# A change to a kernel

A Trainium2 kernel in Tile for eight cores. Each change is traced through the code before it is run; then its result is given, and at the end why.

## The inputs

From the reference program:

~~~python
D_MODEL = 1024
BATCH = 1
SEQ = 1024
DEPTH = 1
GRID_W = 64
CTX_LEN = 256
N_MIXERS = 2
N_MOD = 6
NORM_EPS = 1e-6
NA_HEADS = 16
NA_HEAD_DIM = D_MODEL // NA_HEADS
NA_WIN_H = 8
NA_WIN_W = 16
HY_FILTER_WIDTH = 64
HY_EMB_DIM = 33
HY_BANDS = (HY_EMB_DIM - 1) // 2
HY_SHORT_WIDTH = 3
HY_DECAY_TARGET = 1e-2
HY_SHORT_DECAY_PCT = 0.3
HY_LONG_DECAY_PCT = 1.5
D_FF = 2816
FFN_CONV_WIDTH = 3
kernel_name = 'hybrid_na_hyena_diffusion_block'
~~~

The reference program's inputs, by name, type and shape, before any split over the cores:

~~~text
x: bfloat16 [1, 1024, 1024]
c: bfloat16 [1, 1024]
ctx: bfloat16 [1, 256, 1024]
c_ctx: bfloat16 [1024]
l0_w_mod: bfloat16 [1024, 6144]
l0_b_mod: bfloat16 [6144]
l0_norm1: bfloat16 [1024]
l0_norm2: bfloat16 [1024]
l0_na_w_qkv: bfloat16 [1024, 3072]
l0_na_q_gain: bfloat16 [64]
l0_na_k_gain: bfloat16 [64]
l0_na_rpb: bfloat16 [16, 15, 31]
l0_na_w_o: bfloat16 [1024, 1024]
l0_ffn_w_up: bfloat16 [1024, 5632]
l0_ffn_conv_w: bfloat16 [3, 2816]
l0_ffn_conv_b: bfloat16 [2816]
l0_ffn_w_down: bfloat16 [2816, 1024]
l1_w_mod: bfloat16 [1024, 6144]
l1_b_mod: bfloat16 [6144]
l1_norm1: bfloat16 [1024]
l1_norm2: bfloat16 [1024]
l1_hy_w_in: bfloat16 [1024, 3072]
l1_hy_b_in: bfloat16 [3072]
l1_hy_short_w: bfloat16 [3, 3072]
l1_hy_short_b: bfloat16 [3072]
l1_hy_f_w1: bfloat16 [33, 64]
l1_hy_f_b1: bfloat16 [64]
l1_hy_f_w2: bfloat16 [64, 64]
l1_hy_f_b2: bfloat16 [64]
l1_hy_f_w3: bfloat16 [64, 64]
l1_hy_f_b3: bfloat16 [64]
l1_hy_f_wout: bfloat16 [64, 2048]
l1_hy_f_freq: bfloat16 [64]
l1_hy_d_bias: bfloat16 [1024]
l1_hy_w_out: bfloat16 [1024, 1024]
l1_hy_b_out: bfloat16 [1024]
l1_ffn_w_up: bfloat16 [1024, 5632]
l1_ffn_conv_w: bfloat16 [3, 2816]
l1_ffn_conv_b: bfloat16 [2816]
l1_ffn_w_down: bfloat16 [2816, 1024]
~~~

## The kernel

This version passes the check below. Parts that the changes do not touch are left out, as marked.

~~~python
import numpy as np
import ml_dtypes
from concourse import act_sets, mybir
import concourse.bass as bass
F32 = mybir.dt.float32
BF = mybir.dt.bfloat16
H16 = mybir.dt.float16
ALU = mybir.AluOpType
AF = mybir.ActivationFunctionType
AX = mybir.AxisListType
ET = mybir.EngineType
G8 = [list(range(8))]
CORES = ("core_a", "core_b", "hbm")
D = 1024
KC0 = [0, 8, 24, 40]
NKC = [23, 31, 31, 24]
KR0 = [0, 4]
NKR = [11, 12]
MSK = {0: 0, 1: 1, 2: 1, 3: 2}
NEG = 1.0e30
EPS = 1e-6
def input_shard_spec():
    return {
        "c": (None, CORES),
        "c_ctx": (CORES,),
        "l0_w_mod": (CORES, None),
        "l0_na_rpb": (CORES, None, None),
        "l0_ffn_conv_w": (None, CORES),
        "l0_ffn_conv_b": (CORES,),
    }
def _masks():
    m = np.zeros((128, 6, 12 * 31), np.float32)
    for g in range(2):
# ... lines 34 to 41 stand in the diff
                kc = KC0[j] + np.arange(nc_)
                ok = ((kr >= r0) & (kr < r0 + 8))[:, None] & ((kc >= c0) & (kc < c0 + 16))[None, :]
                m[p, g * 3 + q3, : nk * nc_] = np.where(ok, 0.0, NEG).reshape(-1)
    return m.astype(ml_dtypes.bfloat16)
def kernel(tc, ins, outs):
    nc = tc.nc
    import contextlib
    with contextlib.ExitStack() as es:
        cp = es.enter_context(tc.tile_pool(name="const", bufs=1))
        wp = es.enter_context(tc.tile_pool(name="work", bufs=2))
        pp = es.enter_context(tc.tile_pool(name="psum", bufs=2, space=bass.MemoryType.PSUM))
        def T(shape, dt, name, tag=None):
            return cp.tile(shape, dt, name=name, tag=tag or name)
        es.enter_context(tc.manual_schedule(engines={ET.PE, ET.Activation, ET.DVE, ET.SP}))
        def mm_tile():
            return pp.tile([128, 512], F32, tag="mm", name="mm")
        def tp_tile():
            return pp.tile([128, 1024], H16, tag="tp", name="tp")
        def s_tile():
            return pp.tile([128, 1024], F32, tag="S", name="S")
        DEP = mybir.DependencyInfo(mybir.DependencyClass.Sync, mybir.DependencyReason.DATA)
# ... lines 63 to 122 stand in the diff
                for h in range(2):
# ... lines 124 to 166 stand in the diff
        cvr = T([4, 352], BF, "cvr")
        nc.sync.dma_start(out=cvr[0:3, :], in_=ins["l0_ffn_conv_w"][:, :])
        nc.sync.dma_start(out=cvr[3:4, :], in_=ins["l0_ffn_conv_b"][:].unsqueeze(0))
# ... lines 170 to 200 stand in the diff
        nc.vector.tensor_copy(vecT[:], vps2[:, 0:32])
# ... lines 202 to 207 stand in the diff
        nc.vector.tensor_reduce(m1s[:].rearrange("p k c -> p (k c)"), m1all[:].rearrange("p r f -> p f r"), AX.X, ALU.add)
# ... lines 209 to 333 stand in the diff
        nc.vector.tensor_tensor(qkg[:], gT32[:, 0:1], gT32[:, 1:2], ALU.mult)
# ... lines 335 to 357 stand in the diff
        m2s = T([128, 32], F32, "m2s")
        b2T = T([128, 32], F32, "b2T")
        md = {}
        def mod2():
            mps = mm_tile()
            for ch in range(32):
                nc.tensor.matmul(mps[:, ch:ch + 1], wm2[:, ch * 128:(ch + 1) * 128], sc[:, 0:1], start=True, stop=True)
            md["m2"] = nc.vector.tensor_copy(m2[:], mps[:, 0:32])
            with tc.collective(replica_groups=G8, shared_outs=[m2all[:]], sems=1) as cc:
                (rs,) = cc.sems
                n = cc.remote_dma_broadcast_einops(m2all[:], m2[:], remote_sem=rs, repeat="R p f -> S p R f")
                cc.wait_inc(rs, n, acquire=[m2all[:]])
        def mod2_b():
            tpb = pp.tile([128, 1024], BF, tag="tp", name="tpb")
            nc.tensor.transpose(tpb[:, 0:32], b2[:], identb[0:32, 0:32])
            nc.vector.tensor_copy(b2T[:], tpb[:, 0:32])
            nc.vector.tensor_reduce(m2s[:], m2all[:].rearrange("p r f -> p f r"), AX.X, ALU.add)
            nc.vector.tensor_tensor(m2s[:], m2s[:], b2T[:], ALU.add)
# ... lines 376 to 383 stand in the diff
            for k in range(8):
                nc.tensor.transpose(tpb[:, k * 128:(k + 1) * 128], xo[:, k * 128:(k + 1) * 128], identb[:])
            nc.vector.tensor_copy(xoT[:], tpb[:].rearrange("p (k r) -> p k r", k=8))
        wo = T([128, 8, D], BF, "wo", "wo")
        wup = T([128, 8, 2, 352], BF, "wup")
        wdA = T([128, 3, 3, D], BF, "wdA", "big1")
        wdB = T([128, 3, 3, D], BF, "wdB")
        wdC = T([128, 3, D], BF, "wdC", "wqkv")
        wdD = T([128, 3, D], BF, "wdD", "wdD")
        wdn = [wdB[:, 0], wdB[:, 1], wdB[:, 2], wdD[:], wdA[:, 0], wdA[:, 1], wdA[:, 2], wdC[:]]
        def load_wo():
            for i in range(4):
                after(nc.sync.dma_start(out=wo[:, 2 * i:2 * i + 2, :], in_=ins["l0_na_w_o"].rearrange("(k p) f -> p k f", p=128)[:, 2 * i:2 * i + 2, :]), md["m2"])
        def load_wup():
# ... lines 398 to 404 stand in the diff
        kT3 = kT[:, 0:1024].rearrange("p (r c) -> p r c", c=64)
        oTs = [T([128, 8, 64], H16, f"oTs{g}") for g in range(2)]
        oTr = [T([128, 8, 64], H16, f"oTr{g}") for g in range(2)]
        units = [(g, j, h) for g in range(2) for j in range(4) for h in range(2)]
        st = {}
        def geo(u):
            g, j, h = units[u]
            nr, ncl = NKR[g], NKC[j]
            n = 256 + nr * ncl
            nb0 = min(nr, 256 // ncl)
            off = 256 - nb0 * ncl
            chunks = [(0, 128), (128, 128)]
            for i in range(3):
                chunks.append((256 + 4 * i * ncl, min(4, nr - 4 * i) * ncl))
            return g, j, h, nr, ncl, n, nb0, off, chunks
        def at_s(p):
            Ss = [s_tile(), s_tile()]
            for piece in range(3):
                for hh in range(2):
# ... lines 424 to 430 stand in the diff
                        nc.tensor.matmul(S[:, off + 256:512], lhs, kT3[hp, KR0[g]:KR0[g] + nb0, KC0[j]:KC0[j] + ncl], start=True, stop=True)
                    elif nr > nb0:
                        nc.tensor.matmul(S[:, 512:512 + (nr - nb0) * ncl], lhs, kT3[hp, KR0[g] + nb0:KR0[g] + nr, KC0[j]:KC0[j] + ncl], start=True, stop=True)
            for hh in range(2):
                u = 2 * p + hh
                g, j, h, nr, ncl, n, nb0, off, chunks = geo(u)
                sb = wp.tile([128, 640], F32, tag="sb", name="sb", bufs=2)
                mx = wp.tile([128, 1], F32, tag="mx", name="mx", bufs=4)
                nc.vector.tensor_tensor_reduce(sb[:, 0:n], Ss[hh][:, off:off + n], Bt[g, MSK[j], h][:], 1.0, 3.0e38, ALU.add, ALU.min, mx[:])
                P = Pst[u % 4]
                st["exp", u] = nc.scalar.activation(P[:, 0:n], sb[:, 0:n], AF.Exp, bias=mx[:, 0:1], scale=-1.0)
                st[u] = P
        def at_t(u):
            g, j, h, nr, ncl, n, nb0, off, chunks = geo(u)
            P = st[u]
            tp = tp_tile()
            for ci, (c0, w) in enumerate(chunks):
                nc.tensor.transpose(tp[:, ci * 128:(ci + 1) * 128], P[:, c0:c0 + 128], ident)
            PT = wp.tile([128, 640], H16, tag="PT", name="PT", bufs=4)
            if u % 4 == 3:
                nc.scalar.copy(PT[:], tp[:, 0:640])
            else:
                nc.vector.tensor_copy(PT[:], tp[:, 0:640])
            st[u] = PT
        def at_v(u):
            g, j, h, nr, ncl, n, nb0, off, chunks = geo(u)
            PT = st[u]
            if h == 0:
                st["o", g, j] = mm_tile()
            ops = st["o", g, j]
            o = ops[:, h * 65:(h + 1) * 65]
            for ci, (c0, w) in enumerate(chunks):
                rhs = vctx[:, ci, h, :] if ci < 2 else V2[0:w, KR0[g] // 4 + ci - 2, j, h * 65:(h + 1) * 65]
                nc.tensor.matmul(o, PT[0:w, ci * 128:(ci + 1) * 128], rhs, start=(ci == 0), stop=(ci == 4))
            if h == 1:
                o3 = ops[:, 0:130].rearrange("p (h d) -> p h d", h=2)
                rc = wp.tile([128, 2, 1], F32, tag="rc", name="rc")
                nc.vector.reciprocal(rc[:], o3[:, :, 64:65])
                on = wp.tile([128, 2, 64], H16, tag="on", name="on")
                nc.vector.tensor_tensor(on[:], o3[:, :, 0:64], rc[:].broadcast_to([128, 2, 64]), ALU.mult)
                st["on", g, j] = on
# ... lines 472 to 478 stand in the diff
                (rs,) = cc.sems
                n = cc.remote_dma_broadcast_einops(oTr[g][:], oTs[g][:], remote_sem=rs, rearrange="R P S F -> S P R F")
                cc.wait_inc(rs, n, acquire=[oTr[g][:]])
        x1T = [T([128, 8, 64], F32, f"x1T{g}") for g in range(2)]
        h2 = [T([128, 8, 64], H16, f"h2_{g}") for g in range(2)]
        h2t = T([128, 2, 8, 512], H16, "h2t", "xin")
        h2all = [h2t[:, g] for g in range(2)]
        def oproj_a(g, half):
            if half == 0:
                st["sq", g] = wp.tile([128, 8, 64], BF, tag="w2", name="sq2", bufs=4)
                st["xA", g] = wp.tile([128, 8, 64], F32, tag="w2", name="x1A", bufs=4)
            ps3 = mm_tile()[:, 0:256].rearrange("p (j r) -> p j r", j=4)
            x1 = x1T[g]
            hs = slice(4 * half, 4 * half + 4)
            for j in range(4):
                for s in range(8):
                    jj = 4 * half + j
                    nc.tensor.matmul(ps3[:, j, :], wo[:, s, jj * 128:(jj + 1) * 128], oTr[g][:, s, :], start=(s == 0), stop=(s == 7))
            for j in range(4):
                jj = 4 * half + j
                nc.vector.scalar_tensor_tensor(x1[:, jj, :], ps3[:, j, :], G1[:, jj:jj + 1], xoT[:, jj, g * 64:(g + 1) * 64], ALU.mult, ALU.add)
            nc.scalar.activation(st["sq", g][:, hs, :], x1[:, hs, :], AF.Square)
            nc.gpsimd.tensor_tensor(st["xA", g][:, hs, :], x1[:, hs, :], A2[:, hs].unsqueeze(2).broadcast_to([128, 4, 64]), ALU.mult)
        def oproj_b(g):
            pn = st["pn", g] = mm_tile()
            for j in range(8):
                nc.tensor.matmul(pn[0:64, 0:1], st["sq", g][:, j, :], ones[:], start=(j == 0), stop=(j == 7))
            r2 = st["r2", g] = wp.tile([64, 1], F32, tag="r2", name="r2")
            nc.vector.tensor_scalar(r2[:], pn[0:64, 0:1], 1.0 / D, EPS, ALU.mult, ALU.add)
            nc.gpsimd.tensor_tensor(r2[:], r2[:], mhalf[0:64, 0:1], ALU.pow)
        def oproj_c(g):
            pn = st["pn", g]
            nc.tensor.matmul(pn[:, 64:128], st["r2", g][:, 0:1].broadcast_to([64, 128]), identf[:], start=True, stop=True)
            xr = wp.tile([128, 8, 64], F32, tag="w2", name="xr", bufs=4)
            nc.vector.tensor_tensor(xr[:], st["xA", g][:], pn[:, 64:128].unsqueeze(1).broadcast_to([128, 8, 64]), ALU.mult)
            nc.vector.tensor_tensor(h2[g][:], xr[:], SH2.unsqueeze(2).broadcast_to([128, 8, 64]), ALU.add)
            with tc.collective(replica_groups=G8, shared_outs=[h2all[g]], sems=1) as cc:
                (rs,) = cc.sems
                n = cc.remote_dma_broadcast_einops(h2all[g], h2[g][:].rearrange("p k r -> p (k r)"), remote_sem=rs, repeat="R p f -> S p R f")
                cc.wait_inc(rs, n, acquire=[h2all[g]])
        gT = [T([128, 3, 512], BF, f"gT{g}", ("mk", "gT1")[g]) for g in range(2)]
        gTr = [T([128, 8, 3, 64], BF, f"gTr{g}", f"wm{g + 1}") for g in range(2)]
# ... lines 521 to 528 left out
        def up_mm(g, t, i):
            hv = h2all[g].rearrange("p s (k r) -> p s k r", k=8)
            n = 128 if t < 2 else 96
            if i == 1:
                st["up", t] = s_tile()
            o = st["up", t][0:n, 512 * (1 - i):512 * (2 - i)]
            for k in range(8):
                nc.tensor.matmul(o, wup[:, k, i, t * 128:t * 128 + n], hv[:, :, k, :], start=(k == 0), stop=(k == 7))
        def up_ev(g, t):
            n = 128 if t < 2 else 96
            ps = st["up", t]
            pg, pa = ps[0:n, 0:512], ps[0:n, 512:1024]
            tt = wp.tile([128, 512], F32, tag="w2", name="tt", bufs=4)
            tv = tt[0:n, :]
            first = nc.scalar.activation(tv, pg, AF.Identity, bias=CB[0:n, t:t + 1], scale=CW[0:n, t, 1:2])
            nc.vector.scalar_tensor_tensor(tv[:, 1:512], pg[:, 0:511], CW[0:n, t, 0:1], tv[:, 1:512], ALU.mult, ALU.add)
            nc.vector.scalar_tensor_tensor(tv[:, 0:511], pg[:, 1:512], CW[0:n, t, 2:3], tv[:, 0:511], ALU.mult, ALU.add)
# ... lines 546 to 549 left out
            else:
                nc.vector.scalar_tensor_tensor(tv[:, 0:1], edge[0:n, t, 2:3], CW[0:n, t, 0:1], tv[:, 0:1], ALU.mult, ALU.add)
            ge = wp.tile([128, 512], F32, tag="w2", name="ge", bufs=4)
            nc.scalar.activation(ge[0:n, :], tv, AF.Gelu)
            m = 511 if g == 0 else 512
            nc.vector.tensor_tensor(gT[g][0:n, t, 0:m], pa[:, 0:m], ge[0:n, 0:m], ALU.mult)
            return first
        def up_edge():
            hv = h2all[1].rearrange("p s (k r) -> p s k r", k=8)
            pe = mm_tile()
            for t in range(3):
                n = 128 if t < 2 else 96
                for k in range(8):
                    nc.tensor.matmul(pe[0:n, t:t + 1], wup[:, k, 1, t * 128:t * 128 + n], hv[:, 0, k, 0:1], start=(k == 0), stop=(k == 7))
            nc.vector.tensor_copy(edge[:, 0:2, 3], pe[:, 0:2])
            nc.vector.tensor_copy(edge[0:96, 2, 3:4], pe[0:96, 2:3])
            e = wp.tile([128, 3], F32, tag="e", name="e")
            nc.vector.tensor_tensor(e[:], edge[:, :, 3], CW[:, :, 2], ALU.mult)
            nc.vector.tensor_tensor(e[:], e[:], edge[:, :, 0], ALU.add)
            e2 = wp.tile([128, 3], F32, tag="e2", name="e2")
            nc.scalar.activation(e2[:], e[:], AF.Gelu)
            nc.vector.tensor_tensor(gT[0][:, :, 511], e2[:], edge[:, :, 1], ALU.mult)
        def exchange_g(g):
            with tc.collective(replica_groups=G8, shared_outs=[gTr[g][:]], sems=1) as cc:
                (rs,) = cc.sems
                n = cc.remote_dma_broadcast_einops(gTr[g][:], gT[g][:].rearrange("p t (s f) -> p t s f", s=8), remote_sem=rs,
                                                   rearrange="R P t S F -> S P R t F")
                cc.wait_inc(rs, n, acquire=[gTr[g][:]])
        fin = [T([64, D], BF, f"fin{g}", ("xo", "Tall")[g]) for g in range(2)]
        finr = [T([64, 8, D], BF, f"finr{g}", ("wo", "xin")[g]) for g in range(2)]
        def down(g, parts):
            for j0, nj in parts:
                ps = mm_tile()
                ps3 = ps[:, 0:nj * 64].rearrange("p (j r) -> p j r", j=nj)
# ... lines 584 to 592 left out
                ob = wp.tile([128, nj, 64], BF, tag="w2", name="ob", bufs=4)
                for j in range(nj):
                    jj = j0 + j
                    nc.vector.scalar_tensor_tensor(ob[:, j, :], ps3[:, j, :], G2[:, jj:jj + 1], x1T[g][:, jj, :], ALU.mult, ALU.add)
# ... lines 597 to 599 left out
        def finish():
            if not pend:
                return
            g, j0, nj, ob = pend.pop()
            w = nj * 128
            tp = pp.tile([64, 1024], BF, tag="tp", name="tpo")
            for j in range(nj):
                nc.tensor.transpose(tp[:, j * 128:(j + 1) * 128], ob[:, j, :], identb[:])
            c0 = j0 * 128
            fs = fin[g][:, c0:c0 + w]
            nc.vector.tensor_copy(fs, tp[:, 0:w])
            ff = finr[g][:].rearrange("p s d -> p (s d)")[:, finpos[g]:finpos[g] + 8 * w]
            finpos[g] += 8 * w
            fr = ff.rearrange("p (s d) -> p s d", s=8)
            with tc.collective(replica_groups=G8, shared_outs=[fr], sems=1) as cc:
                (rs,) = cc.sems
                n = cc.remote_dma_broadcast_einops(fr, fs, remote_sem=rs, repeat="R p f -> S p R f")
                cc.wait_inc(rs, n, acquire=[fr])
            nc.sync.dma_start(out=outs[0][0, g * 512:(g + 1) * 512, c0:c0 + w].rearrange("(s p) d -> p s d", p=64), in_=fr)
        NP = len(units) // 2
        def attn_step(i):
            if i < NP:
                at_s(i)
            if 0 <= i - 1 < NP:
                at_t(2 * i - 2)
                at_t(2 * i - 1)
            if 0 <= i - 2 < NP:
                at_v(2 * i - 4)
                at_v(2 * i - 3)
            if 0 <= i - 3 < NP:
# ... lines 630 to 660 stand in the diff
                oproj_a(0, 0)
            if i == 8:
                oproj_a(0, 1)
            if i == 9:
                oproj_b(0)
                oproj_c(0)
        exchange_o(1)
        wps = s_tile()
        for i in range(16):
            nc.tensor.matmul(wps[:, 0:256], ident, idf[:], start=True, stop=True)
        nc.scalar.activation(warm[:], warm[:], AF.Gelu)
        oproj_a(1, 0)
        oproj_a(1, 1)
        up_mm(0, 0, 1)
        up_mm(0, 0, 0)
        oproj_b(1)
        f0 = up_ev(0, 0)
        up_mm(0, 1, 1)
        oproj_c(1)
        up_mm(0, 1, 0)
        for s in range(3, 6):
            load_wdn(s, f0)
        up_ev(0, 1)
        up(0, 2)
        up_edge()
        exchange_g(0)
        f1 = up(1, 0)
        for s in range(6, 8):
# ... lines 689 to 695 left out
~~~

## The check

Each version is built for the chip and then run in the instruction-level simulator with its race detector on. The run must end, and the outputs must be finite and agree with the reference within bounds. A version can fail by a data race, a semaphore race, a deadlock, NaN or inf, wrong values, a read of memory that it has not written, or a refusal by the build. The simulator fills memory that was never written with NaN and refuses most reads of bytes that still belong to an earlier tile. Tile gives a tile its slot at its first write; tiles of one tag take their slots in the order in which the code first writes them, while other ready work may be reordered; a deadlock over slots is found when the kernel is built.

## Change 1, to the kernel above

~~~diff
--- before.py
+++ after.py
@@ -34,8 +34,8 @@
         for q3, j in ((0, 0), (1, 1), (2, 3)):
             nk, nc_ = NKR[g], NKC[j]
             for p in range(128):
-                qr = 8 * g + 7 - p // 16
-                qc = 16 * j + 15 - p % 16
+                qr = 8 * g + p // 16
+                qc = 16 * j + p % 16
                 r0 = min(max(qr - 4, 0), 8)
                 c0 = min(max(qc - 8, 0), 48)
                 kr = KR0[g] + np.arange(nk)
@@ -63,60 +63,69 @@
         def after(inst, other):
             tc.add_manual_dep(inst.ins, other.ins.name, DEP, reason="prefetch order")
         craw = T([128, 2], BF, "craw")
-        nc.sync.dma_start(out=craw[:, 0:1], in_=ins["c"][0].unsqueeze(1))
+        nc.scalar.dma_start(out=craw[:, 0:1], in_=ins["c"][0].unsqueeze(1))
         nc.scalar.dma_start(out=craw[:, 1:2], in_=ins["c_ctx"][:].unsqueeze(1))
+        wm1 = T([128, 2048], BF, "wm1", "wm1")
+        nc.scalar.dma_start(out=wm1[:], in_=ins["l0_w_mod"][:, 0:2048])
+        pid = nc.sync.partition_id()
+        xo = T([128, D], BF, "xo")
+        for hf in range(2):
+            nc.sync.dma_start(out=xo[hf * 64:(hf + 1) * 64, :], in_=ins["x"][0, bass.ds(pid * 64 + hf * 512, 64), :])
+        idf_d = nc.inline_tensor(np.concatenate([np.eye(128), np.eye(128)[::-1]], axis=1).astype(np.float16), name="ident_h")
+        idf = T([128, 256], H16, "idf")
+        nc.sync.dma_start(out=idf[:], in_=idf_d[:])
+        ident, flip = idf[:, 0:128], idf[:, 128:256]
+        xc = T([32, D], BF, "xc")
+        nc.sync.dma_start(out=xc[:], in_=ins["ctx"][0, bass.ds(pid * 32, 32), :])
+        wqkv = T([128, 8, 384], BF, "wqkv", "wqkv")
+        wq_src = ins["l0_na_w_qkv"].rearrange("(k p) f -> p k f", p=128)
+        def load_w(i):
+            return nc.sync.dma_start(out=wqkv[:, :, i * 128:(i + 1) * 128], in_=wq_src[:, :, bass.ds(pid * 128 + i * 1024, 128)])
+        load_w(1)
         identb_d = nc.inline_tensor(np.eye(128).astype(ml_dtypes.bfloat16), name="ident_b")
         identb = T([128, 128], BF, "identb")
-        nc.scalar.dma_start(out=identb[:], in_=identb_d[:])
-        wm1 = T([128, 2048], BF, "wm1", "wm1")
-        nc.sync.dma_start(out=wm1[:], in_=ins["l0_w_mod"][:, 0:2048])
+        nc.sync.dma_start(out=identb[:], in_=identb_d[:])
         vec = T([32, 128], BF, "vec")
         nc.sync.dma_start(out=vec[0:16, :], in_=ins["l0_b_mod"][0:2048].rearrange("(a b) -> a b", b=128))
         nc.sync.dma_start(out=vec[16:24, :], in_=ins["l0_norm1"][:].rearrange("(a b) -> a b", b=128))
         nc.sync.dma_start(out=vec[24:32, :], in_=ins["l0_norm2"][:].rearrange("(a b) -> a b", b=128))
-        xin = T([128, 10, D], BF, "xin", "xin")
-        xsrc = ins["x"][0].rearrange("(t p) d -> p t d", p=128)
-        def load_x(t):
-            return nc.sync.dma_start(out=xin[:, t:t + 2, :], in_=xsrc[:, t:t + 2, :])
-        load_x(0)
-        idf_d = nc.inline_tensor(np.concatenate([np.eye(128), np.eye(128)[::-1]], axis=1).astype(np.float16), name="ident_h")
-        idf = T([128, 256], H16, "idf")
-        nc.sync.dma_start(out=idf[:], in_=idf_d[:])
-        ident, flip = idf[:, 0:128], idf[:, 128:256]
         zt = T([1, 1240], BF, "zt")
         nc.gpsimd.memset(zt[:], 0.0)
         NPAD = 155
         tab = nc.dram_tensor("rpb_tab", [1, 1240], BF)
         nc.sync.dma_start(out=zt[0:1, NPAD:NPAD + 930], in_=ins["l0_na_rpb"].rearrange("h a b -> (h a b)").unsqueeze(0))
-        pid = nc.sync.partition_id()
-        wqkv = T([128, 8, 384], BF, "wqkv", "wqkv")
-        wq_src = ins["l0_na_w_qkv"].rearrange("(k p) f -> p k f", p=128)
-        def load_w(i):
-            return nc.sync.dma_start(out=wqkv[:, :, i * 128:(i + 1) * 128], in_=wq_src[:, :, bass.ds(pid * 128 + i * 1024, 128)])
         wz = T([128, 512], BF, "wz", "wdD")
         nc.gpsimd.memset(wz[:], 0.0)
         wps = s_tile()
         def fill(n):
             for i in range(n):
                 nc.tensor.matmul(wps[:, 0:512], wz[:, 0:128], wz[:], start=True, stop=True)
-        fill(5)
-        Pst = [T([128, 640], H16, f"P{i}") for i in range(4)]
-        for i in range(4):
-            nc.gpsimd.memset(Pst[i][:], 0.0)
+        fill(3)
         warm = T([128, 1], F32, "warm")
         nc.vector.memset(warm[:], 1.0)
         nc.scalar.add_instruction(mybir.InstLoadActFuncSet(name=nc.get_next_instruction_name(), act_func_set_id=[a.name for a in act_sets.SETS].index("natural_log_exp_and_others"), engine=ET.Activation, ins=[], outs=[]))
         nc.scalar.activation(warm[:], warm[:], AF.Ln)
         ones = T([128, 1], BF, "ones")
         nc.vector.memset(ones[:], 1.0)
+        blk = T([128, 128], BF, "blk")
+        nc.vector.memset(blk[:], 0.0)
+        for h in range(2):
+            nc.vector.memset(blk[64 * h:64 * h + 64, 64 * h:64 * h + 64], 1.0)
         mhalf = T([128, 1], F32, "mhalf")
         nc.vector.memset(mhalf[:], -0.5)
         epsc = T([128, 1], F32, "epsc")
         nc.vector.memset(epsc[:], EPS)
-        vsb = T([128, 8, 2, 65], H16, "vsb")
-        nc.vector.memset(vsb[:, :, :, 64:65], 1.0)
+        gT32 = T([128, 14], F32, "gT32")
+        nc.vector.memset(gT32[:], 0.0)
         vctx = T([128, 2, 2, 65], H16, "vctx")
         nc.vector.memset(vctx[:, :, :, 64:65], 1.0)
+        V2 = T([128, 4, 4, 130], H16, "V2")
+        nc.gpsimd.memset(V2[:], 1.0)
+        VW = T([128, 2, 4, 256], H16, "VW")
+        nc.gpsimd.memset(VW[:], 0.0)
+        Pst = [T([128, 640], H16, f"P{i}") for i in range(4)]
+        for i in range(4):
+            nc.gpsimd.memset(Pst[i][:], 0.0)
         Bt = {}
         for g in range(2):
             for q3, j in ((0, 0), (1, 1), (2, 3)):
@@ -124,43 +133,63 @@
                     Bt[g, q3, h] = T([128, 256 + NKR[g] * NKC[j]], BF, f"B{g}{q3}{h}")
                     nc.gpsimd.memset(Bt[g, q3, h][:, 0:256], 0.0)
         def rsqrt(out, in_, n):
-            nc.scalar.activation(out, in_, AF.Ln, bias=epsc[:, 0:1], scale=1.0 / n)
+            nc.scalar.activation(out, in_, AF.Ln, bias=epsc[0:out.shape[0], 0:1], scale=1.0 / n)
             nc.scalar.activation(out, out, AF.Exp, scale=-0.5)
+        ss = T([128, 2], F32, "ss")
+        rstd = T([128, 2], F32, "rstd")
         ce = T([128, 2], F32, "ce")
         nc.scalar.activation(ce[:], craw[:], AF.Exp, scale=-1.0)
         nc.vector.tensor_scalar(ce[:], ce[:], 1.0, None, ALU.add)
         nc.vector.reciprocal(ce[:], ce[:])
         sc = T([128, 2], H16, "sc")
         nc.vector.tensor_tensor(sc[:], craw[:], ce[:], ALU.mult)
+        junk = wp.tile([128, D], BF, tag="w2", name="junk", bufs=4)
+        nc.scalar.activation(junk[:], xo[:], AF.Square, accum_out=ss[:, 0:1])
+        rsqrt(rstd[:, 0:1], ss[:, 0:1], D)
+        xh = wp.tile([128, D], H16, tag="w2", name="xh", bufs=4)
+        nc.vector.tensor_scalar(xh[:], xo[:], rstd[:, 0:1], None, ALU.mult)
+        tp = tp_tile()
+        for k in range(8):
+            nc.tensor.transpose(tp[:, k * 128:(k + 1) * 128], xh[:, k * 128:(k + 1) * 128], ident)
         mps = mm_tile()
         for ch in range(16):
             nc.tensor.matmul(mps[:, ch * 2:ch * 2 + 2], wm1[:, ch * 128:(ch + 1) * 128], sc[:], start=True, stop=True)
-        fill(3)
+        hown = [T([128, 8, 64], H16, f"hown{i}") for i in range(2)] + [T([128, 8, 32], H16, "hown2")]
+        hbig = T([128, 20 * 512], H16, "hbig", "big1")
+        hall = [hbig[:, 0:4096].rearrange("p (s f) -> p s f", s=8), hbig[:, 4096:8192].rearrange("p (s f) -> p s f", s=8),
+                hbig[:, 8192:10240].rearrange("p (s f) -> p s f", s=8)]
+        def gather_h(i):
+            with tc.collective(replica_groups=G8, shared_outs=[hall[i]], sems=1) as cc:
+                (rs,) = cc.sems
+                n = cc.remote_dma_broadcast_einops(hall[i], hown[i][:].rearrange("p k r -> p (k r)"), remote_sem=rs, repeat="R p f -> S p R f")
+                cc.wait_inc(rs, n, acquire=[hall[i]])
         m1 = T([128, 32], F32, "m1")
+        tpv = tp[:].rearrange("p (k r) -> p k r", k=8)
+        nc.vector.tensor_copy(hown[0][:], tpv[:, :, 0:64])
+        gather_h(0)
         m1done = nc.vector.tensor_copy(m1[:], mps[:, 0:32])
         m1all = T([128, 8, 32], F32, "m1all", "mall")
         with tc.collective(replica_groups=G8, shared_outs=[m1all[:]], sems=1) as cc:
             (rs,) = cc.sems
             n = cc.remote_dma_broadcast_einops(m1all[:], m1[:], remote_sem=rs, repeat="R p f -> S p R f")
             cc.wait_inc(rs, n, acquire=[m1all[:]])
-        after(load_w(2), m1done)
-        for t in (2, 4, 6):
-            load_x(t)
+        nc.vector.tensor_copy(hown[1][:], tpv[:, :, 64:128])
+        gather_h(1)
+        fill(6)
         nc.sync.dma_start(out=tab[:, :], in_=zt[:])
-        load_w(0)
-        load_w(1)
-        TL = 520
+        TL = 480
         Tall = T([128, 2, TL], BF, "Tall")
         for h in range(2):
             nc.sync.dma_start(
                 out=Tall[:, h, :],
                 in_=bass.AP(tensor=tab, offset=NPAD + h * 465 - 132, ap=[[31, 8], [1, 16], [1, TL]]),
             )
+        after(load_w(2), m1done)
+        load_w(0)
         gk = T([2, 128], BF, "gk")
         for i, nm in enumerate(("l0_na_q_gain", "l0_na_k_gain")):
             nc.sync.dma_start(out=gk[i:i + 1, :].rearrange("o (h d) -> o h d", h=2),
                               in_=ins[nm][:].unsqueeze(0).unsqueeze(0).broadcast_to([1, 2, 64]))
-        nc.sync.dma_start(out=xin[:, 8:10, :], in_=ins["ctx"][0].rearrange("(t p) d -> p t d", p=128))
         mk_d = nc.inline_tensor(_masks(), name="na_masks")
         mk = T([128, 6, 372], BF, "mk")
         nc.sync.dma_start(out=mk[:], in_=mk_d[:])
@@ -170,31 +199,13 @@
         identf_d = nc.inline_tensor(np.eye(64).astype(np.float32), name="ident_f")
         identf = T([64, 64], F32, "identf")
         nc.sync.dma_start(out=identf[:], in_=identf_d[:])
-        wm2 = T([128, 4096], BF, "wm2", "wm2")
-        b2 = T([32, 128], BF, "b2")
-        xo = T([128, D], BF, "xo")
-        for i in range(2):
-            nc.sync.dma_start(out=wm2[:, 2048 * i:2048 * i + 2048], in_=ins["l0_w_mod"][:, 2048 + 2048 * i:4096 + 2048 * i])
-        nc.sync.dma_start(out=b2[:], in_=ins["l0_b_mod"][2048:6144].rearrange("(a b) -> a b", b=128))
-        for hf in range(2):
-            nc.sync.dma_start(out=xo[hf * 64:(hf + 1) * 64, :], in_=ins["x"][0, bass.ds(pid * 64 + hf * 512, 64), :])
-        xT = T([128, 8, 1280], BF, "xT", "big1")
-        ss = T([128, 10], F32, "ss")
-        rstd = T([128, 10], F32, "rstd")
-        def x_tile(t):
-            tp = pp.tile([128, 1024], BF, tag="tp", name="tpx")
-            for k in range(8):
-                nc.tensor.transpose(tp[:, k * 128:(k + 1) * 128], xin[:, t, k * 128:(k + 1) * 128], identb[:])
-            nc.vector.tensor_copy(xT[:, :, t * 128:(t + 1) * 128], tp[:].rearrange("p (k r) -> p k r", k=8))
-        def x_stat(t):
-            junk = wp.tile([128, D], BF, tag="w2", name="junk", bufs=4)
-            nc.scalar.activation(junk[:], xin[:, t, :], AF.Square, accum_out=ss[:, t:t + 1])
-        def x_rstd(t0, t1):
-            rsqrt(rstd[:, t0:t1], ss[:, t0:t1], D)
-        for t in range(4):
-            x_stat(t)
-        x_rstd(0, 4)
-        x_tile(0)
+        nc.scalar.activation(junk[0:32, :], xc[:], AF.Square, accum_out=ss[0:32, 1:2])
+        rsqrt(rstd[0:32, 1:2], ss[0:32, 1:2], D)
+        xch = wp.tile([32, D], H16, tag="w2", name="xch", bufs=4)
+        nc.vector.tensor_scalar(xch[:], xc[:], rstd[0:32, 1:2], None, ALU.mult)
+        tpc = tp_tile()
+        for k in range(8):
+            nc.tensor.transpose(tpc[:, k * 32:(k + 1) * 32], xch[:, k * 128:(k + 1) * 128], ident[0:32, 0:32])
         vps2 = pp.tile([128, 64], BF, tag="mm", name="vps2")
         nc.tensor.transpose(vps2[:, 0:32], vec[:], identb[0:32, 0:32])
         vecT = T([128, 32], F32, "vecT")
@@ -202,6 +213,7 @@
         N1, N2 = vecT[:, 16:24], vecT[:, 24:32]
         b1p = T([128, 8], F32, "b1p")
         nc.vector.tensor_scalar(b1p[:], vecT[:, 8:16], 1.0, None, ALU.add)
+        fill(6)
         A1 = T([128, 8, 2], F32, "A1")
         SH1 = T([128, 8, 2], H16, "SH1")
         m1s = T([128, 16, 2], F32, "m1s")
@@ -209,125 +221,103 @@
         nc.vector.tensor_tensor(A1[:], m1s[:, 8:16, :], b1p[:].unsqueeze(2).broadcast_to([128, 8, 2]), ALU.add)
         nc.vector.tensor_tensor(A1[:], A1[:], N1.unsqueeze(2).broadcast_to([128, 8, 2]), ALU.mult)
         nc.vector.tensor_tensor(SH1[:], m1s[:, 0:8, :], vecT[:, 0:8].unsqueeze(2).broadcast_to([128, 8, 2]), ALU.add)
-        x_tile(1)
-        fill(3)
         wx = T([128, 8, 384], H16, "wx")
-        wc = T([128, 8, 256], H16, "wc")
-        for k in range(8):
-            nc.vector.tensor_scalar(wx[:, k, 256:384], wqkv[:, k, 256:384], A1[:, k, 0:1], None, ALU.mult)
-        brow = [T([128, 384], F32, "brow0"), T([128, 256], F32, "brow1")]
-        bcol = T([128, 6], H16, "bcol")
+        def scale_w(c, nact):
+            cs = slice(c * 128, c * 128 + 128)
+            for k in range(8):
+                if k >= 8 - nact:
+                    nc.scalar.activation(wx[:, k, cs], wqkv[:, k, cs], AF.Identity, scale=A1[:, k, 0:1])
+                else:
+                    nc.vector.tensor_scalar(wx[:, k, cs], wqkv[:, k, cs], A1[:, k, 0:1], None, ALU.mult)
+        bcol = T([128, 4], F32, "bcol")
         def bias_cols(chunks):
             ps = mm_tile()
-            for i in chunks:
+            for c in chunks:
                 for k in range(8):
-                    nc.tensor.matmul(ps[:, 2 * i:2 * i + 2], wqkv[:, k, i * 128:(i + 1) * 128], SH1[:, k, :], start=(k == 0), stop=(k == 7))
-            lo, hi = 2 * chunks[0], 2 * chunks[-1] + 2
-            nc.vector.tensor_copy(bcol[:, lo:hi], ps[:, lo:hi])
-        def bias_row(c, chunks):
-            ps = mm_tile()
-            for i in chunks:
-                nc.tensor.matmul(ps[:, i * 128:(i + 1) * 128], bcol[:, 2 * i + c:2 * i + c + 1].broadcast_to([128, 128]), ident, start=True, stop=True)
-            lo, hi = 128 * chunks[0], 128 * chunks[-1] + 128
-            d = 128 * c
-            nc.vector.tensor_copy(brow[c][:, lo - d:hi - d], ps[:, lo:hi])
-        x_tile(2)
-        fill(2)
-        bias_cols([2])
-        bias_row(0, [2])
-        x_tile(3)
-        def scale_qk(w, t, c, lo):
-            dst, src, sc1 = w[:, t, 0:256], wqkv[:, t, lo:lo + 256], A1[:, t, c:c + 1]
-            if t < 4:
-                nc.vector.tensor_scalar(dst, src, sc1, None, ALU.mult)
-            elif t < 6:
-                nc.scalar.activation(dst, src, AF.Identity, scale=sc1)
-            else:
-                nc.gpsimd.tensor_scalar(dst, src, sc1, None, ALU.mult)
-        def v_tile(t):
-            ps = mm_tile()
-            for k in range(8):
-                nc.tensor.matmul(ps[:, 0:128], xT[:, k, t * 128:(t + 1) * 128], wx[:, k, 256:384], start=(k == 0), stop=(k == 7))
-            nc.vector.scalar_tensor_tensor(vsb[:, t, :, 0:64], ps[:, 0:128].rearrange("p (h d) -> p h d", h=2), rstd[:, t:t + 1],
-                                           brow[0][:, 256:384].rearrange("p (h d) -> p h d", h=2), ALU.mult, ALU.add)
-        for t in range(4, 8):
-            x_stat(t)
-        x_rstd(4, 8)
-        v_tile(0)
-        v_tile(1)
-        for t in range(2, 6):
-            x_tile(t + 2)
-            v_tile(t)
-        v_tile(6)
-        v_tile(7)
-        for t in range(8):
-            scale_qk(wx, t, 0, 0)
-        bias_cols([0, 1])
-        bias_row(0, [0, 1])
-        V2 = T([128, 4, 4, 130], H16, "V2")
-        vs4 = vsb[:].rearrange("p (i e) h d -> p i e (h d)", e=2)
-        for j in range(4):
-            for u in range(2):
-                for e in range(2):
-                    d0 = (e * 2 + u) * NKC[j]
-                    nc.sync.dma_start(out=V2[d0:d0 + NKC[j], :, j, :],
-                                      in_=vs4[u * 64 + KC0[j]:u * 64 + KC0[j] + NKC[j], :, e, :])
+                    nc.tensor.matmul(ps[:, c:c + 1], wqkv[:, k, c * 128:(c + 1) * 128], SH1[:, k, 0:1], start=(k == 0), stop=(k == 7))
+            nc.vector.tensor_copy(bcol[:, chunks[0]:chunks[-1] + 1], ps[:, chunks[0]:chunks[-1] + 1])
+        scale_w(1, 3)
+        hc = wp.tile([128, 8, 32], F32, tag="hc", name="hc", bufs=1)
+        nc.vector.tensor_tensor(hc[:], tpc[:, 0:256].rearrange("p (k r) -> p k r", k=8), A1[:, :, 1:2].broadcast_to([128, 8, 32]), ALU.mult)
+        hcdone = nc.vector.tensor_tensor(hown[2][:], hc[:], SH1[:, :, 1:2].broadcast_to([128, 8, 32]), ALU.add)
+        gather_h(2)
+        bias_cols([1, 2])
+        scale_w(2, 3)
+        scale_w(0, 0)
         qT = T([128, 2, 4, 8, 16], H16, "qT")
         kT = T([128, 1280], H16, "kT")
-        ssq = T([128, 10, 4], F32, "ssq")
-        rq = T([128, 10, 4], F32, "rq")
-        last_qk = {}
-        qps = {}
-        pst, sqs, qks, tpt = {}, {}, {}, {}
-        def nsub(t):
-            return 2 if t >= 8 else 4
-        def qk_mm(t):
-            ps = pst[t] = mm_tile()
-            w = wc if t >= 8 else wx
+        qkd = {}
+        ps_of, sum_of = {}, {}
+        def proj(nm, i):
+            c = "qkv".index(nm)
+            n = 512 if i < 2 else 256
+            if nm == "v":
+                ps = mm_tile()[:, 0:n]
+            else:
+                S = s_tile()
+                ps = S[:, 0:n]
+                sum_of[nm, i] = S[:, 512:512 + n]
+            ps_of[nm, i] = ps
+            hv = hall[i].rearrange("p s (k r) -> p s k r", k=8)
+            w = wx if i < 2 else wqkv
             for k in range(8):
-                nc.tensor.matmul(ps[:, 0:256], xT[:, k, t * 128:(t + 1) * 128], w[:, k, 0:256], start=(k == 0), stop=(k == 7))
-        def qk_a(t):
-            ps = pst[t]
-            ctx = t >= 8
-            ncol = nsub(t) * 64
-            qp = wp.tile([128, 256], F32, tag="qp", name="qp", bufs=4)
-            qps[t] = qp
-            nc.vector.scalar_tensor_tensor(qp[:, 0:ncol], ps[:, 0:ncol], rstd[:, t:t + 1], brow[1 if ctx else 0][:, 0:ncol], ALU.mult, ALU.add)
-            if ctx:
-                nc.vector.scalar_tensor_tensor(vctx[:, t - 8, :, 0:64], ps[:, 128:256].rearrange("p (h d) -> p h d", h=2), rstd[:, t:t + 1],
-                                               brow[1][:, 128:256].rearrange("p (h d) -> p h d", h=2), ALU.mult, ALU.add)
-            sq = sqs[t] = wp.tile([128, 256], F32, tag="sq", name="sq", bufs=2)
-            nc.scalar.activation(sq[:, 0:ncol], qp[:, 0:ncol], AF.Square)
-        def qk_b(t):
-            ns = nsub(t)
-            nc.vector.tensor_reduce(ssq[:, t, 0:ns], sqs[t][:, 0:ns * 64].rearrange("p (s d) -> p s d", d=64), AX.X, ALU.add)
-            rsqrt(rq[:, t, 0:ns], ssq[:, t, 0:ns], 64)
-        def qk_c(t):
-            ns = nsub(t)
-            ncol = ns * 64
-            qk = qks[t] = wp.tile([128, 256], H16, tag="qk", name="qk")
-            nc.vector.tensor_tensor(qk[:, 0:ncol].rearrange("p (s d) -> p s d", d=64), qps[t][:, 0:ncol].rearrange("p (s d) -> p s d", d=64),
-                                    rq[:, t, 0:ns].unsqueeze(2).broadcast_to([128, ns, 64]), ALU.mult)
-        def qk_d(t):
-            qk = qks[t]
+                nc.tensor.matmul(ps, w[:, k, c * 128:(c + 1) * 128], hv[:, :, k, :], start=(k == 0), stop=(k == 7))
+        def qk_sq(nm, i):
+            c = "qkv".index(nm)
+            ps = ps_of[nm, i]
+            n = ps.shape[1]
+            sq = wp.tile([128, 512], BF, tag="sq", name="sq", bufs=2)
+            if i < 2:
+                nc.scalar.activation(sq[:, 0:n], ps, AF.Square, bias=bcol[:, c:c + 1])
+            else:
+                nc.scalar.activation(sq[:, 0:n], ps, AF.Square)
+            qkd["sq", nm, i] = sq
+        def qk_sum(nm, i):
+            n = 512 if i < 2 else 256
+            nc.tensor.matmul(sum_of[nm, i], blk[:], qkd["sq", nm, i][:, 0:n], start=True, stop=True)
+        def qk_fin(nm, i):
+            c = "qkv".index(nm)
+            ps = ps_of[nm, i]
+            n = ps.shape[1]
+            rs = wp.tile([128, 512], F32, tag="w2", name="rs", bufs=4)
+            rsqrt(rs[:, 0:n], sum_of[nm, i], 64)
+            if nm == "q":
+                qn = wp.tile([128, 512], H16, tag="vt", name="qn", bufs=2)
+                nc.vector.scalar_tensor_tensor(qn[:], ps, bcol[:, c:c + 1], rs[:], ALU.add, ALU.mult)
+                qkd["q", i] = nc.vector.tensor_scalar(qT[:, i].rearrange("p j u v -> p u j v"), qn[:].rearrange("p (u j v) -> p u j v", u=8, j=4),
+                                                      qkg[:, 0:1], None, ALU.mult)
+            elif i < 2:
+                qkd["k", i] = nc.vector.scalar_tensor_tensor(kT[:, i * 512:i * 512 + 512], ps, bcol[:, c:c + 1], rs[:], ALU.add, ALU.mult)
+            else:
+                qkd["k", i] = nc.vector.tensor_tensor(kT[:, 1024:1280], ps, rs[:, 0:256], ALU.mult)
+        def v_ev(i):
+            vt = qkd["v", i] = wp.tile([128, 512], H16, tag="vt", name="vt", bufs=2)
+            if i < 2:
+                nc.scalar.activation(vt[:], ps_of["v", i], AF.Identity, bias=bcol[:, 2:3])
+                v3 = vt[:].rearrange("p (r c) -> p r c", c=64)
+                for j in range(4):
+                    nc.vector.tensor_copy(VW[:, i, j, 0:8 * NKC[j]].rearrange("p (r c) -> p r c", r=8), v3[:, :, KC0[j]:KC0[j] + NKC[j]])
+            else:
+                nc.scalar.copy(vt[:, 0:256], ps_of["v", i])
+        def v_tp(i):
             tp = tp_tile()
-            if t < 8:
-                nc.tensor.transpose(tp[:, 0:128], qk[:, 0:128], flip)
-                nc.tensor.transpose(tp[:, 128:256], qk[:, 128:256], ident)
-                u0 = 6 - (2 * t) % 8
-                nc.scalar.activation(qT[:, t // 4, :, u0:u0 + 2, :].rearrange("p j u v -> p u j v"),
-                                     tp[:, 0:128].rearrange("p (u j v) -> p u j v", u=2, j=4), AF.Identity, scale=qkg[:, 0:1])
-                last_qk[t] = nc.scalar.copy(kT[:, t * 128:(t + 1) * 128], tp[:, 128:256])
+            if i < 2:
+                for ii in range(2):
+                    for j in range(4):
+                        b = (ii * 4 + j) * 128
+                        nc.tensor.transpose(tp[:, b:b + 128], VW[:, i, j, 4 * ii * NKC[j]:4 * ii * NKC[j] + 128], ident)
+                for ii in range(2):
+                    nc.vector.tensor_copy(V2[:, 2 * i + ii].rearrange("p j (h d) -> p j h d", h=2)[:, :, :, 0:64],
+                                          tp[:, ii * 512:ii * 512 + 512].rearrange("p (j h d) -> p j h d", j=4, h=2))
             else:
-                nc.tensor.transpose(tp[:, 0:128], qk[:, 0:128], ident)
-                last_qk[t] = nc.scalar.copy(kT[:, t * 128:(t + 1) * 128], tp[:, 0:128])
+                for ci in range(2):
+                    nc.tensor.transpose(tp[:, ci * 128:ci * 128 + 128], qkd["v", i][:, ci * 128:ci * 128 + 128], ident)
+                nc.vector.tensor_copy(vctx[:, :, :, 0:64], tp[:, 0:256].rearrange("p (c h d) -> p c h d", c=2, h=2))
         gp = pp.tile([128, 64], BF, tag="mm", name="gp")
         nc.tensor.transpose(gp[:, 0:2], gk[:], identb[0:2, 0:2])
         for i in range(3):
             n = 128 if i < 2 else 96
             nc.tensor.transpose(gp[0:n, 2 + 4 * i:6 + 4 * i], cvr[:, i * 128:i * 128 + n], identb[0:4, 0:4])
-        gT32 = T([128, 14], F32, "gT32")
-        nc.vector.memset(gT32[:], 0.0)
         nc.vector.tensor_copy(gT32[:, 0:10], gp[:, 0:10])
         nc.vector.tensor_copy(gT32[0:96, 10:14], gp[0:96, 10:14])
         qkg = T([128, 1], F32, "qkg")
@@ -335,23 +325,48 @@
         nc.vector.tensor_scalar(qkg[:], qkg[:], -0.125, None, ALU.mult)
         CW = gT32[:, 2:14].rearrange("p (t w) -> p t w", w=4)
         CB = CW[:, :, 3]
+        Tn = T([128, 2, TL], BF, "Tn")
+        tS = s_tile()
+        for h in range(2):
+            nc.tensor.matmul(tS[:, h * 512:h * 512 + TL], flip, Tall[:, h, :], start=True, stop=True)
+        nc.scalar.copy(Tn[:], tS[:].rearrange("p (h f) -> p h f", h=2)[:, :, 0:TL])
         for (g, q3, h), b in Bt.items():
             j = (0, 1, 3)[q3]
             n = NKR[g] * NKC[j]
             off = 132 + (KR0[g] - 8 * g) * 31 + (KC0[j] - 16 * j)
-            src = Tall[:, h, off:off + NKR[g] * 31].rearrange("p (a b) -> p a b", b=31)[:, :, 0:NKC[j]]
+            src = Tn[:, h, off:off + NKR[g] * 31].rearrange("p (a b) -> p a b", b=31)[:, :, 0:NKC[j]]
             nc.gpsimd.tensor_tensor(b[:, 256:256 + n].rearrange("p (a b) -> p a b", b=NKC[j]),
                                     mk[:, g * 3 + q3, 0:n].rearrange("p (a b) -> p a b", b=NKC[j]), src, ALU.subtract)
-        def prep_ctx(i):
-            if i in (0, 1):
-                x_tile(8 + i)
-            if i in (1, 2):
-                x_stat(7 + i)
-                for t in range(4 * i - 4, 4 * i):
-                    scale_qk(wc, t, 1, 128)
-            if i == 3:
-                x_rstd(8, 10)
-                bias_row(1, [1, 2])
+        fill(4)
+        proj("k", 0)
+        qk_sq("k", 0)
+        bias_cols([0])
+        proj("v", 0)
+        qk_sum("k", 0)
+        qk_fin("k", 0)
+        proj("q", 0)
+        v_ev(0)
+        qk_sq("q", 0)
+        proj("k", 1)
+        qk_sum("q", 0)
+        qk_sq("k", 1)
+        v_tp(0)
+        proj("v", 1)
+        qk_fin("q", 0)
+        qk_sum("k", 1)
+        proj("k", 2)
+        qk_fin("k", 1)
+        qk_sq("k", 2)
+        proj("v", 2)
+        qk_sum("k", 2)
+        qk_fin("k", 2)
+        v_ev(1)
+        v_ev(2)
+        wm2 = T([128, 4096], BF, "wm2", "wm2")
+        b2 = T([32, 128], BF, "b2")
+        for i in range(2):
+            after(nc.sync.dma_start(out=wm2[:, 2048 * i:2048 * i + 2048], in_=ins["l0_w_mod"][:, 2048 + 2048 * i:4096 + 2048 * i]), qkd["k", 0])
+        nc.sync.dma_start(out=b2[:], in_=ins["l0_b_mod"][2048:6144].rearrange("(a b) -> a b", b=128))
         A2 = T([128, 8], F32, "A2")
         m2all = T([128, 8, 32], F32, "m2all", "mall")
         m2 = T([128, 32], F32, "m2")
@@ -376,8 +391,6 @@
             nc.vector.tensor_scalar(A2[:], m2s[:, 16:24], 1.0, None, ALU.add)
             nc.vector.tensor_tensor(A2[:], A2[:], N2, ALU.mult)
         G1, SH2, G2 = m2s[:, 0:8], m2s[:, 8:16], m2s[:, 24:32]
-        order = (0, 1, 2, 3, 4, 5, 8, 9, 6, 7)
-        no = len(order)
         xoT = T([128, 8, 128], BF, "xoT")
         def xo_t():
             tpb = pp.tile([128, 1024], BF, tag="tp", name="tpb")
@@ -398,7 +411,7 @@
             wu_src = ins["l0_ffn_w_up"].rearrange("(k p) f -> p k f", p=128)
             for i in range(2):
                 for kk in range(0, 8, 4):
-                    after(nc.sync.dma_start(out=wup[:, kk:kk + 4, i, :], in_=wu_src[:, kk:kk + 4, bass.ds(pid * 352 + i * 2816, 352)]), last_qk[9])
+                    after(nc.sync.dma_start(out=wup[:, kk:kk + 4, i, :], in_=wu_src[:, kk:kk + 4, bass.ds(pid * 352 + i * 2816, 352)]), qkd["k", 1])
         def load_wdn(s, dep):
             after(nc.sync.dma_start(out=wdn[s][:, 0:2, :], in_=ins["l0_ffn_w_down"][s * 352:s * 352 + 256, :].rearrange("(t p) f -> p t f", p=128)), dep)
             after(nc.sync.dma_start(out=wdn[s][0:96, 2, :], in_=ins["l0_ffn_w_down"][s * 352 + 256:s * 352 + 352, :]), dep)
@@ -424,7 +437,7 @@
                     g, j, h, nr, ncl, n, nb0, off, chunks = geo(2 * p + hh)
                     S = Ss[hh]
                     hp = slice(64 * h, 64 * h + 64)
-                    lhs = qT[hp, g, 3 - j, :, :].rearrange("p u v -> p (u v)")
+                    lhs = qT[hp, g, j, :, :].rearrange("p u v -> p (u v)")
                     if piece == 0:
                         nc.tensor.matmul(S[:, off:off + 256], lhs, kT[hp, 1024:1280], start=True, stop=True)
                     elif piece == 1:
@@ -472,7 +485,7 @@
         def at_n(u):
             g, j, h = units[u]
             tp = tp_tile()
-            nc.tensor.transpose(tp[:, 0:128], st["on", g, j][:].rearrange("p h d -> p (h d)"), flip)
+            nc.tensor.transpose(tp[:, 0:128], st["on", g, j][:].rearrange("p h d -> p (h d)"), ident)
             nc.scalar.copy(oTs[g][:, :, 16 * j:16 * j + 16], tp[:, 0:128].rearrange("p (r c) -> p r c", c=16))
         def exchange_o(g):
             with tc.collective(replica_groups=G8, shared_outs=[oTr[g][:]], sems=1) as cc:
@@ -630,31 +643,24 @@
                 at_n(2 * i - 5)
             if i in (1, 2, 3):
                 load_wdn(i - 1, st["exp", 2 * i])
-        for i in range(no + 4):
-            if 0 <= i - 3 < no:
-                qk_c(order[i - 3])
-            if i < no:
-                qk_mm(order[i])
-            if 0 <= i - 3 < no:
-                qk_d(order[i - 3])
-            if i < no:
-                qk_a(order[i])
-            if 0 <= i - 1 < no:
-                qk_b(order[i - 1])
-            prep_ctx(i)
-            if i == 5:
+        for i in range(NP + 3):
+            if i == 1:
+                qk_sum("q", 1)
+                qk_fin("q", 1)
+            attn_step(i)
+            if i == 0:
+                proj("q", 1)
+                qk_sq("q", 1)
+                v_tp(1)
+                v_tp(2)
+                load_wup()
+            if i == 2:
                 mod2()
-            if i == 8:
+                load_wo()
+            if i == 3:
                 xo_t()
-            if i == 9:
-                load_wo()
-            if i >= 12:
-                attn_step(i - 12)
-            if i == 12:
-                load_wup()
-        mod2_b()
-        for i in range(2, NP + 3):
-            attn_step(i)
+            if i == 4:
+                mod2_b()
             if i == 6:
                 exchange_o(0)
             if i == 7:
~~~

### Trace

1. Hunks in order.
   - `_masks`: query index goes from reversed to plain.
   - Loads: `craw` and `wm1` move to the scalar queue; `xo`, `idf`, `xc`, `load_w(1)` come early; `xin` goes.
   - Setup: new `blk`, early `gT32` memset, `V2` filled with 1.0, `VW` with 0; `vsb` goes.
   - Own-row norm: `xh`, `hown`, `hbig` (tag "big1"), `gather_h`; `TL` 520 to 480.
   - Context: `xch`, `tpc`, `hc`. Then `scale_w`, a new `bias_cols`, `proj`, `qk_sq`, `qk_sum`, `qk_fin`, `v_ev`, `v_tp`, using tags S, mm, tp, "sq", "vt", "w2".
   - `Tn`, from a flip matmul into an S tile.
   - The `load_wup` dependency moves to `qkd["k", 1]`, and the `wm2` loads gain one on `qkd["k", 0]`. `at_s` uses `j` in place of `3 - j`; `at_n` uses `ident`. New main loop.

2. Query order. `qT` is written through `"p j u v -> p u j v"` from `qn` seen as `(u j v)` with u=8, j=4, v=16. Token 64u+16j+v lands at [j,u,v], so `lhs` row p = 16u+v. The mask has `qr = 8 * g + p // 16` and `qc = 16 * j + p % 16`, which agrees. `at_n` no longer flips, and column 16r+c goes to `oTs[:, r, 16j+c]`, the same order.

3. Is the bias table still reversed? `Tall` row p=16a+b starts at 31a+b, which suited reversed queries (7-a, 15-b). `flip` as stationary operand gives Tn[m] = Tall[127-m]; row 127-p has a'=7-a, b'=15-b, so `Tn` is in plain order. Range: g=0, j=0 has off=132 and 132+11·31=473, under 480. g=1, j=1 has off=132-124-8=0, and 372 fits. The highest DRAM element is 488+217+15+479=1199, below 1240. Each h writes 480 fp32 at column 512h, 1920 bytes, inside one 2 KiB bank. A float16 stationary with a bfloat16 moving operand mirrors the unchanged `wm1` (BF) with `sc` (H16) matmul, and products with one are exact.

4. Gather layout. Core s holds x rows 64s and 512+64s. `hown[0]` takes `tpv[:, :, 0:64]`, `hown[1]` 64:128. `hall[i]` is [128,8,512] with f=(k r), so `hv[:, :, k, :]` is 8x64 columns, token 64s+r, N=512. For i=2, `hbig[:, 8192:10240]` is 8x256, k=8 by r=32, N=256; `xc` holds ctx rows 32s. `hbig` has 10240 columns, so nothing overruns. Each gather names a disjoint view and ends in `cc.wait_inc(..., acquire=[hall[i]])` before any `proj` reads it.

5. Arithmetic. x rows: xh = x·rstd, `wx` is scaled by A1 column 0, and `bcol` is W against SH1 column 0: the former formula with rstd applied earlier. Context: `hc` times A1 column 1, plus SH1 column 1, then raw `wqkv`, so i=2 rightly adds no bias. Head sums: `blk` is 1 on two 64x64 blocks, so each output partition holds its own head's sum, and `rsqrt(..., 64)` follows. `epsc[0:out.shape[0]]` gives 32 rows for `rstd[0:32, 1:2]`. Both loads feeding `bias_cols([1, 2])` precede it, and `load_w(0)` precedes `bias_cols([0])`.

6. V blocks. `VW[:, i, j, 0:8*NKC[j]]` is at most 248 wide. For ii=1, ncl=31 the slice is 124:252, inside 256; columns 248 to 251 hold the memset zero. Is V2's row order right? Block 2i+ii, partition r·ncl+c, matches the chunk start 256+4·i·ncl; `V2[0:w, KR0[g]//4+ci-2]` uses blocks 0-2 for g=0 and 1-3 for g=1. Data goes to d=0:64 of 65, so columns 64 and 129 keep 1.0. `vctx` keeps its ones from the vector memset.

7. S slots, two of two banks each. wps takes the first and tS the second, freed by the `Tn` copy. `fill(4)` is the last use of wps and precedes `proj("k", 0)`. Then k0 and q0 take slots; k1 needs k0's, freed by `qk_fin("k", 0)`, earlier in code. k2 needs q0's: `qk_sum("q", 0)` is on PE after `proj("k", 1)` but before `proj("k", 2)`, and `qk_fin("q", 0)` also precedes it. `at_s(0)` takes k1's and k2's, both finished. `proj("q", 1)` follows `at_s(0)` and needs the first of its tiles, read by `tensor_tensor_reduce`. At i=1, `qk_fin("q", 1)` stands before `at_s(1)`, which needs that slot. No cycle.

8. mm slots: bias, v0, v1, v2. v1 takes the bias slot after its copy; v2 takes v0's after `v_ev(0)`. The mps of `mod2` comes at i=2, after `v_ev(1)` and `v_ev(2)`. tp: the `xh` tile is freed by the second `hown` copy, `tpc` by `hc`; each `v_tp` evacuates its own.

9. SBUF tags. "vt" has two slots: vt0, qn0, vt1, vt2, qn1. vt2 takes qn0's slot after the `qT` write and lives until `v_tp(2)`; qn1 takes vt1's after its VW copies. "sq": k1 needs k0's, released by `qk_sum("k", 0)`, earlier on PE. "w2" has four: junk, xh, xch, rs; the second rs needs one of them released, and junk's last write, the `xc` square, is earlier. All close in code order.

10. Does the fixed engine order knot? PE's `v_tp(0)` waits for DVE VW copies, which wait for ACT `v_ev(0)`; ACT reaches that after the k0 rsqrt, which needs `qk_sum("k", 0)`, before `v_tp(0)` on PE. ACT's `qk_sq("k", 1)` waits for `proj("k", 1)`, which precedes `qk_sum("q", 0)`; that needs `qk_sq("q", 0)`, already past on ACT. SP waits on qkd k0, k1, exp and m2 in that kind of order, none depending on a later SP load.

11. Shared constant tags. wdA ("big1") is first loaded after f0, long after `proj("q", 1)` last reads `hbig`; 18432 bytes fit under 20480. wdC ("wqkv") comes after `proj("v", 2)`, the last reader of `wqkv`. fin1 shares `Tall`, and the tag takes the larger size. "xin" shrinks to 16384, and the removed `wc`, `vsb`, `qp` and `brow` outweigh VW, `Tn` and `hown`; no space concern.

12. Banks and operands. Projection and sum sit in different banks of an S tile, so the `start=True` of the sum cannot clear the projection's bits; the Trainium skill says that flag clears only the bank it writes. Each new VectorE op has at most one PSUM tensor: `hc` (tpc), the k/q stt (ps), `tensor_tensor(kT..., ps, rs)`. New GpSimd work touches only SBUF (`Tn`, `V2`, `VW`). All PSUM writes are by PE.

13. First use of moved names: `qkg` is computed before `qk_fin("q", 0)`; `gT32` is memset early, then copied from gp; qT half 1 is written at i=1 and first read at i=4; V2 blocks 2-3 at i=0, first read at i=2. G1 is ready from `mod2_b` at i=4, before `oproj_a` at i=7. The printed lines use no removed name; lines 521-528 and 689-695 are left out.

14. Forecast: no fault appears. The riskiest new access is the shared S tile of `proj`/`qk_sum` among attention tiles, closed by `qk_fin("q", 1)` standing before `attn_step(1)`. The version is expected to pass.

Verdict before the run: it passes the check (chance of passing: 80 in 100).

### Result

The version passed the check.

## Why change 1 passed

A near version deadlocked:

~~~text
concourse.bass_interp.DeadlockException: Deadlock detected!
Tile S_602 (needed by I-604, InstMatmult from kernel.py::442) is waiting for a slot of tag 'S' (without tag= or offset=, a tile's tag is its name) of pool 'psum' (bufs=2); all of that tag's slots are held by S_571, S_601.
If the tiles on a line above must be live at the same time, raise bufs= for their tag or give some of them another tag.
Core 0, ins I-605, InstMatmult from kernel.py::444 deadlocked waiting for instruction I-604, InstMatmult from kernel.py::442 to start in instruction I-605
[cut]
~~~

From that version to this one:

~~~diff
--- before.py
+++ after.py
@@ -645,4 +645,7 @@
                 load_wdn(i - 1, st["exp", 2 * i])
         for i in range(NP + 3):
+            if i == 1:
+                qk_sum("q", 1)
+                qk_fin("q", 1)
             attn_step(i)
             if i == 0:
@@ -652,7 +655,4 @@
                 v_tp(2)
                 load_wup()
-            if i == 1:
-                qk_sum("q", 1)
-                qk_fin("q", 1)
             if i == 2:
                 mod2()
~~~

The riskiest place is PSUM tag 'S', which has `bufs=2`. `proj("q", 1)` at i == 0 opens an `s_tile()` whose last accesses are `qk_sum("q", 1)`, which writes its second half, and `qk_fin("q", 1)`, which reads both halves. `at_s(1)` opens two more S tiles. In this version both calls stand before `attn_step(1)`, so the projection's tile is released before the second of those tiles needs its slot.

The near version ran the same two calls after `attn_step(i)`. Its message says S_602 waits while S_571 and S_601 hold both slots. The message does not label them, but the lines it names, 442 and 444, are the piece-0 and piece-1 matmuls of `at_s`, and the repair moves only the last accesses of the `proj("q", 1)` tile. So S_571 is that tile, and S_601 and S_602 are the pair of `at_s(1)`. I-604 is then the piece-0 matmul that first writes S_602, and I-605, the first head's piece-1 matmul, waits behind it in PE order. The `qk_sum` that `qk_fin` needs before S_571 can go comes later still on PE, because `tc.manual_schedule` lists `ET.PE`; so nothing can move.

The deciding rule, a slot taken at first write and kept until the last access, comes from the check's description and the message. The near version's deadlock was found at the build, so no program existed.

On a chip. No chip run of this version is shown, and a pass in the simulator leaves that open.

The trace in hindsight. The forecast was right. Step 7 decided it: it walked the S slots through `at_s(0)` and `proj("q", 1)` and closed on `qk_fin("q", 1)` before `at_s(1)`, the very order the near version lacked. Recounted: 473 and 1199 in step 3, 252 in step 6, 18432 under 20480 in step 11. Step 10's SP order, "in that kind of order", was loose rather than traced, and step 13 named left-out lines without resting on them. The pass settles for the simulator the open doubts on the reversed bias table, the V2 row order and the engine order.

To carry over. When work that holds a two-slot PSUM tile is interleaved into a loop on an in-order PE, check that the tile's last reader is issued before the loop's next pair of tiles of that tag is first written.
